# A change to a kernel

A Trainium2 kernel in Tile. Each change is traced through the code before it is run; then its result is given, and at the end why.

## The inputs

From the reference program:

~~~python
D_MODEL = 2048
BATCH = 1
SEQ = 256
DEPTH = 2
HEAD_DIM = 128
BRANCH_HEADS = 4
BRANCH_WIDTH = BRANCH_HEADS * HEAD_DIM
N_BRANCH = 4
A_KV_HEADS = 2
A_HALF_WINDOW = 128
B_WIN_ROWS = 8
B_WIN_COLS = 16
C_PATTERNS = ((128, 1), (512, 4), (2048, 16))
C_GROUPS = len(C_PATTERNS)
C_KV_HEADS = BRANCH_HEADS
D_KV_HEADS = 2
GRID_W = 64
ROPE_THETA = 10000.0
Q_BLOCK = 128
NORM_EPS = 1e-6
F32 = jnp.float32
IN_SPLITS = (
    BRANCH_WIDTH, A_KV_HEADS * HEAD_DIM, A_KV_HEADS * HEAD_DIM, BRANCH_WIDTH,
    BRANCH_WIDTH, BRANCH_WIDTH, BRANCH_WIDTH, BRANCH_WIDTH,
    C_GROUPS * BRANCH_WIDTH, C_KV_HEADS * HEAD_DIM, C_KV_HEADS * HEAD_DIM, BRANCH_WIDTH,
    BRANCH_WIDTH, D_KV_HEADS * HEAD_DIM, D_KV_HEADS * HEAD_DIM, BRANCH_WIDTH,
    N_BRANCH * D_MODEL,
)
IN_WIDTH = sum(IN_SPLITS)
IN_OFFSETS = tuple(int(o) for o in np.cumsum(IN_SPLITS)[:-1])
kernel_name = 'hybrid_gated_four_mixer_encoder'
_drawn_inputs = setup_inputs
def setup_inputs(seed: int = 0) -> dict:
    key = jax.random.key(seed)
    ks = jax.random.split(key, 11)
    nrm = jax.random.normal
    return {
        'x': nrm(ks[0], (BATCH, SEQ, D_MODEL), F32),
        'norm_g': 1.0 + 0.02 * nrm(ks[1], (DEPTH, D_MODEL), F32),
        'w_in': nrm(ks[2], (DEPTH, D_MODEL, IN_WIDTH), F32) * D_MODEL ** -0.5,
        'gate_b': 0.1 * nrm(ks[3], (DEPTH, N_BRANCH, D_MODEL), F32),
        'a_sink': 0.5 * nrm(ks[4], (DEPTH, BRANCH_HEADS), F32),
        'b_rpb': 0.1 * nrm(ks[5], (DEPTH, BRANCH_HEADS, 2 * B_WIN_ROWS - 1, 2 * B_WIN_COLS - 1), F32),
        'd_q_norm': 1.0 + 0.02 * nrm(ks[6], (DEPTH, HEAD_DIM), F32),
        'd_k_norm': 1.0 + 0.02 * nrm(ks[7], (DEPTH, HEAD_DIM), F32),
        'w_branch': nrm(ks[8], (DEPTH, N_BRANCH, BRANCH_WIDTH, D_MODEL), F32) * BRANCH_WIDTH ** -0.5,
        'w_out': nrm(ks[9], (DEPTH, D_MODEL, D_MODEL), F32) * D_MODEL ** -0.5,
        'final_norm_g': 1.0 + 0.02 * nrm(ks[10], (D_MODEL,), F32),
    }
def setup_inputs(seed=0):
    import zlib
    import numpy as np
    out = dict(_drawn_inputs(seed))
    spreads = {}
    factors = {'norm_g': 8.0,
     'gate_b': 8.0,
     'a_sink': 8.0,
     'b_rpb': 6.749,
     'd_q_norm': 8.0,
     'd_k_norm': 8.0,
     'final_norm_g': 2.865}
    for name, (base, spread) in spreads.items():
        noise = np.random.default_rng([zlib.crc32(name.encode()), seed]).standard_normal(out[name].shape)
        drawn = base * np.exp(spread * noise) if base else spread * noise
        out[name] = __import__('jax').numpy.asarray(drawn.astype(out[name].dtype))
    for name, factor in factors.items():
        out[name] = (out[name] * factor).astype(out[name].dtype)
    return out
~~~

## The kernel

This version passes the check below.

~~~python
from contextlib import ExitStack
import numpy as np
import concourse.bass as bass
import concourse.tile as tile
from concourse import mybir
from concourse._compat import with_exitstack
F32 = mybir.dt.float32
F32R = mybir.dt.float32r
BF16 = mybir.dt.bfloat16
AF = mybir.ActivationFunctionType
ALU = mybir.AluOpType
AX = mybir.AxisListType
PSUM = bass.MemoryType.PSUM
P = 128
SEQ = 256
D = 2048
KT = D // P
DEPTH = 2
HD = 128
GRID_W = 64
ROWS = SEQ // GRID_W
EPS = 1e-6
SCALE = HD ** -0.5
NEG = -1e30
NSUB = 640
OFF = {"aq": 0, "ak": 512, "av": 768, "az": 1024, "bq": 1536, "bk": 2048, "bv": 2560, "bz": 3072,
       "cq": 3584, "ck": 5120, "cv": 5632, "cz": 6144, "dq": 6656, "dk": 7168, "dv": 7424, "dz": 7680,
       "g": 8192}
BR = "ABCD"
TOK = (np.arange(SEQ) % 64) * 4 + np.arange(SEQ) // 64
DPERM = np.r_[0:32, 64:96, 32:64, 96:128]
def unit_list(layer):
    u = []
    def proj(*names):
        u.extend(("M", n, 0) for n in names)
    def gates(x):
        for n in range(4):
            u.append(("G", x, n))
            u.append(("R", x, n))
    proj("ck", "cv", "cq0", "cq1", "cq2", "cz")
    proj("akdk", "avdv", "aq", "az")
    gates("C")
    proj("dq", "dz")
    gates("A")
    proj("bk", "bv", "bq", "bz")
    gates("D")
    gates("B")
    for n in range(4):
        u.append(("P", "o", n))
    return u
def unit_subs(kind):
    return 2 if kind == "R" else 8
def sub_list(layer):
    subs = [(ui, si) for ui, (kind, _, _) in enumerate(unit_list(layer)) for si in range(unit_subs(kind))]
    if layer == 0:
        subs.remove((1, 0))
        subs.insert(1, (1, 0))
    return subs
@with_exitstack
def encoder_kernel(ctx: ExitStack, tc: tile.TileContext, a: dict, out: bass.AP):
    nc = tc.nc
    LD = 4
    LS = 2
    NBUSY = 8
    const = ctx.enter_context(tc.tile_pool(name="const", bufs=1))
    per = ctx.enter_context(tc.tile_pool(name="per", bufs=1))
    stp = ctx.enter_context(tc.tile_pool(name="stp", bufs=13))
    wpool = ctx.enter_context(tc.tile_pool(name="wpool", bufs=4))
    wk = ctx.enter_context(tc.tile_pool(name="wk", bufs=2))
    sm = ctx.enter_context(tc.tile_pool(name="sm", bufs=3))
    ps_main = ctx.enter_context(tc.tile_pool(name="ps_main", bufs=2, space=PSUM))
    ps_sc = ctx.enter_context(tc.tile_pool(name="ps_sc", bufs=2, space=PSUM))
    ps_tp = ctx.enter_context(tc.tile_pool(name="ps_tp", bufs=2, space=PSUM))
    uid = [0]
    def nm(s):
        uid[0] += 1
        return f"{s}_{uid[0]}"
    def st(dt=F32):
        return stp.tile([P, 4, SEQ], dt, tag="st", name=nm("st"))
    def f32(ap):
        return ap.bitcast(F32)
    raw_q = {}
    wstate = {}
    def dma_w(j):
        if j < NSUB:
            t = wpool.tile([P, 1024], F32, tag="raw", name=nm("raw"))
            nc.sync.dma_start(t, a["w"][j])
            raw_q[j] = t
    def split_w(j):
        if j < NSUB:
            raw = raw_q.pop(j)
            hi = wpool.tile([P, 1024], F32R, tag="whi", name=nm("whi"), bufs=3)
            lo = wpool.tile([P, 1024], F32R, tag="wlo", name=nm("wlo"), bufs=3)
            for c in (slice(0, 512), slice(512, 1024)) if j == 0 else (slice(0, 1024),):
                halves(raw[:, c], hi[:, c], lo[:, c])
            wstate[j] = (hi, lo)
    NV = DEPTH * (KT + 4)
    x0 = st().rearrange("p a b -> p (a b)")[:, 0:NV + 2 * SEQ]
    vec = const.tile([P, NV], F32, name="vec")
    xT = {0: x0[:, NV:].rearrange("p (k t) -> p k t", k=2)}
    xm = [per.tile([P, 2, 512], F32, name=f"xm{n}") for n in range(4)]
    def dma_x(i):
        if 0 < i < 8:
            xT[i] = st()[:, 0:2, :]
            nc.sync.dma_start(xT[i], a["x"][:, 2 * i:2 * i + 2, :])
    nc.sync.dma_start(x0, a["x0"])
    raw_q[0] = wpool.tile([P, 1024], F32, tag="raw", name=nm("raw"))
    for q in range(2):
        c = slice(q * 512, (q + 1) * 512)
        nc.sync.dma_start(raw_q[0][:, c], a["w"][0][:, c])
    dma_w(1)
    for j in range(2, LD):
        dma_x(j - 1)
        dma_w(j)
    ones = const.tile([P, P], F32, name="ones")
    nc.vector.memset(ones, 1.0)
    warm = const.tile([P, 1], F32, name="warm")
    zero = const.tile([P, 1], F32, name="zero")
    def sqrt_table(col):
        nc.scalar.activation(warm, col, AF.Sqrt)
        nc.vector.tensor_scalar(zero, warm, -1.0, None, ALU.is_lt)
    sqrt_table(ones[:, 0:1])
    busy = ps_sc.tile([P, 512], F32, tag="sc", name=nm("busy"))
    for i in range(NBUSY):
        nc.tensor.matmul(busy[:, 0:P], ones, ones, start=True, stop=True)
    nc.vector.tensor_copy(vec, x0[:, 0:NV])
    g_sb = vec[:, 0:DEPTH * KT].rearrange("p (l k) -> p l k", l=DEPTH)
    sink = vec[:, DEPTH * KT:].rearrange("p (l h) -> p l h", l=DEPTH)
    nsink = const.tile([P, DEPTH, 4], F32, name="nsink")
    nc.vector.tensor_scalar(nsink, sink, -1.0, None, ALU.mult)
    tab = const.tile([P, 640], F32, name="tab")
    ident = tab[:, 0:128]
    cos1, sin1 = (tab[:, c:c + 256].rearrange("p (b d) -> p b d", b=2) for c in (128, 384))
    msk = const.tile([P, 1664], BF16, name="msk")
    cmask = msk[:, 0:1024].rearrange("p (b m) -> p b m", b=2)
    amask = msk[:, 1024:1536].rearrange("p (b m) -> p b m", b=2)
    bmask = msk[:, 1536:1664].rearrange("p (b m) -> p b m", b=2)
    def squares(ss, n, blk):
        s = wk.tile([P, 512], F32, tag="t2", name=nm("sq"))
        nc.scalar.activation(s, xm[n][:, blk, :], AF.Square, accum_out=ss[:, blk, n:n + 1])
        return s
    def rsqrt(v, n, tag):
        s = sm.tile([P, n], F32, tag="rs" + tag, name=nm("rs"))
        y = sm.tile([P, n], F32, tag="ry" + tag, name=nm("ry"))
        nc.scalar.activation(s, v, AF.Sqrt, bias=zero)
        nc.vector.reciprocal(y, s)
        nc.vector.scalar_tensor_tensor(s, y, -0.5, y, op0=ALU.mult, op1=ALU.mult)
        nc.vector.tensor_tensor(s, s, v, op=ALU.mult)
        nc.vector.scalar_tensor_tensor(y, s, 1.5, y, op0=ALU.add, op1=ALU.mult)
        return y
    hs = {}
    def h_tile(n):
        hs[n] = per.tile([P, 2, 4, SEQ], F32R, tag=f"h{n}", name=nm("h"))
        return hs[n]
    def h_split(layer, kt, x):
        t = hs[kt // 4][:, :, kt % 4, :]
        g = g_sb[:, layer, kt:kt + 1] if layer else x0[:, kt:kt + 1]
        halves(x, t[:, 0, :], t[:, 1, :], g)
    def mm3(o, ah, al, bh, bl, start, stop):
        nc.tensor.matmul(o, ah, bh, start=start, stop=False)
        nc.tensor.matmul(o, ah, bl, start=False, stop=False)
        nc.tensor.matmul(o, al, bh, start=False, stop=stop)
    def mm_m(outs, hi, lo, sh, sl, kt0, nk, lo_last=False):
        h3 = hi.rearrange("p (k m) -> p k m", k=2)
        l3 = lo.rearrange("p (k m) -> p k m", k=2)
        for k in range(2 if lo_last else 0):
            kt = kt0 + k
            for a, b in ((sh, h3), (sl, h3), (sh, l3)):
                for blk, o in outs:
                    nc.tensor.matmul(o, a(kt)[:, blk * P:(blk + 1) * P], b[:, k, :],
                                     start=kt == 0 and a is sh and b is h3, stop=kt == nk - 1 and b is l3)
        for k in range(0 if lo_last else 2):
            kt = kt0 + k
            for blk, o in outs:
                s = slice(blk * P, (blk + 1) * P)
                mm3(o, sh(kt)[:, s], sl(kt)[:, s], h3[:, k, :], l3[:, k, :], kt == 0, kt == nk - 1)
    S = {}
    def layer_stats(layer, ss):
        t = sm.tile([P, 2, 2], F32, tag="ssp", name=nm("ssp"))
        v = sm.tile([P, 2], F32, tag="ssv", name=nm("ssv"))
        nc.vector.tensor_tensor(t, ss[:, :, 0:2], ss[:, :, 2:4], op=ALU.add)
        nc.vector.tensor_tensor(v, t[:, :, 0], t[:, :, 1], op=ALU.add)
        nc.vector.tensor_scalar(v, v, 1.0 / D, EPS, ALU.mult, ALU.add)
        S["rc"] = rsqrt(v, 2, "x")
        ev = sm.tile([P, 2], F32, tag="ev", name=nm("ev"))
        nc.vector.tensor_scalar(ev, v, EPS, None, ALU.mult)
        S["ev"] = ev
        S["rcq"] = sm.tile([P, 2], F32, tag="rcq", name=nm("rcq"))
        nc.vector.tensor_scalar(S["rcq"], S["rc"], SCALE, None, ALU.mult)
    def d_tables(layer, w):
        t = wk.tile([P, 2, 2, 2, HD], F32, tag="u", name=nm("dx"), bufs=1)
        nc.sync.dma_start(t[:, 0].rearrange("p t b d -> p (t b d)"), a["tabx"])
        g = t[:, 1, 0, 0, :]
        nc.sync.dma_start(g, a["dn"][layer, w].partition_broadcast(P))
        o = sm.tile([P, 2, 2, HD], F32, tag="dt", name=nm("dt"), bufs=1)
        for i, c, c2, n in ((0, 0, 0, HD), (1, 0, 64, 64), (1, 64, 0, 64)):
            nc.vector.tensor_tensor(o[:, i, :, c:c + n], t[:, 0, i, :, c:c + n],
                                    g[:, c2:c2 + n].unsqueeze(1).to_broadcast([P, 2, n]), op=ALU.mult)
        S["dt"] = o[:, 0], o[:, 1]
    def rope(ps, dst, blk, cos, sin, scale=None):
        n = ps.shape[-1]
        t = wk.tile([P, 512], F32, tag="t1", name=nm("t1"), bufs=1)[:, 0:n]
        u, o, t3 = (y.rearrange("p (h d) -> p h d", d=HD) for y in (ps, dst, t))
        def mul(out, x, tb, c, w):
            y = tb[:, blk, c:c + w].unsqueeze(1).to_broadcast([P, n // HD, w])
            if scale is None:
                nc.vector.tensor_tensor(out, x, y, op=ALU.mult)
            else:
                nc.vector.scalar_tensor_tensor(out, x, scale, y, op0=ALU.mult, op1=ALU.mult)
        mul(o, u, cos, 0, HD)
        for c in (0, 64):
            mul(t3[:, :, c:c + 64], u[:, :, 64 - c:128 - c], sin, c, 64)
        nc.vector.tensor_tensor(dst, dst, t, op=ALU.add)
    def halves(u, hi, lo, scale=None):
        if scale is None:
            nc.scalar.activation(hi, u, AF.Copy)
            nc.vector.tensor_tensor(lo, u, f32(hi), op=ALU.subtract)
        else:
            nc.scalar.activation(hi, u, AF.Copy, scale=scale)
            nc.vector.scalar_tensor_tensor(lo, u, scale, f32(hi), op0=ALU.mult, op1=ALU.subtract)
    def ev_v(ps, key):
        S[key] = [vview(st(F32R)), vview(st(F32R))]
        for blk in range(2):
            hi, lo = (t[:, blk, :] for t in S[key])
            halves(ps[:, blk, :], hi, lo, S["rc"][:, blk:blk + 1])
    def vview(t):
        return t.rearrange("p a b -> p (a b)").rearrange("p (k m) -> p k m", k=2)
    def turn(u, dst, post, done=None):
        x = u.rearrange("p b (h d) -> p h b d", d=HD)
        y = dst.rearrange("p h (b t) -> p h b t", b=2)
        def f(c):
            for a in range(0, P, 32):
                nc.vector.transpose(y[c:c + 32, :, :, a:a + 32], x[a:a + 32, :, :, c:c + 32])
            if c == 96 and done:
                done()
        post.extend(lambda c=c: f(c) for c in range(0, P, 32))
    def ev_M(layer, name, ps, post):
        rc = [S["rcq" if name[1] == "q" and name[0] != "d" else "rc"][:, blk:blk + 1] for blk in range(2)]
        x, kind = name[0].upper(), name[1]
        if kind == "v":
            ev_v(ps, {"avdv": "avdv", "bv": "Bv", "cv": "Cv"}[name])
            if x == "B":
                b_mask()
            return
        u = wk.tile([P, 2, 512], F32, tag="u", name=nm("u"), bufs=1)
        key = x + name[1:]
        for blk in range(2):
            p, o = ps[:, blk, :], u[:, blk, :]
            if kind == "z":
                s = wk.tile([P, 512], F32, tag="t2", name=nm("zs"))
                nc.scalar.activation(s, p, AF.Sigmoid, scale=rc[blk])
                nc.vector.scalar_tensor_tensor(o, p, rc[blk], s, op0=ALU.mult, op1=ALU.mult)
            elif x == "B":
                nc.scalar.activation(o, p, AF.Copy, scale=rc[blk])
            elif x == "C" or name == "aq":
                rope(p, o, blk, cos1, sin1, rc[blk])
            elif name == "akdk":
                rope(p[:, 0:256], o[:, 0:256], blk, cos1, sin1, rc[blk])
                d_squares(p[:, 256:512], 4, blk)
                if blk == 0:
                    S["dku"] = per.tile([P, 2, 256], F32, tag="dku", name=nm("dku"))
                rope(p[:, 256:512], S["dku"][:, blk, :], blk, *S["dt"])
            else:
                d_squares(p, 0, blk)
                rope(p, o, blk, *S["dt"])
        if name == "akdk":
            k_pair("A", u[:, :, 0:256], post)
        elif x == "C" or kind == "z":
            S[key] = st()
            turn(u, S[key], post)
        else:
            S[key + "h"], S[key + "l"] = st(F32R), st(F32R)
            if x == "D":
                d_norms()
                k_pair("D", S["dku"], post)
            turn_split(u, S[key + "h"], S[key + "l"], post)
    def turned(n=4):
        return wk.tile([P, 4, SEQ], F32, tag="T", name=nm("T"), bufs=1)[:, 0:n, :]
    def turn_split(u, hi, lo, post):
        t = turned(hi.shape[1])
        turn(u, t, post, lambda: halves(t, hi, lo))
    def k_pair(x, u, post):
        t = st(F32R)
        S[x + "kh"], S[x + "kl"] = t[:, 0:2, :], t[:, 2:4, :]
        turn_split(u, S[x + "kh"], S[x + "kl"], post)
    def d_squares(p, c, blk):
        n = p.shape[-1] // HD
        if c == 4 and blk == 0:
            S["dv"] = sm.tile([P, 2, 6], F32, tag="dv", name=nm("dv"))
        s = wk.tile([P, 512], F32, tag="t2", name=nm("dsq"))[:, 0:n * HD]
        nc.scalar.activation(s, p, AF.Square)
        nc.vector.tensor_reduce(S["dv"][:, blk, c:c + n], s.rearrange("p (h d) -> p h d", d=HD), axis=AX.X, op=ALU.add)
    def d_norms():
        dv = S["dv"]
        for blk in range(2):
            nc.vector.tensor_scalar(dv[:, blk, :], dv[:, blk, :], 1.0 / HD, S["ev"][:, blk:blk + 1], ALU.mult, ALU.add)
        f = rsqrt(dv.rearrange("p b h -> p (b h)"), 12, "d").rearrange("p (b h) -> p b h", b=2)
        fq = sm.tile([P, 2, 4], F32, tag="fq", name=nm("fq"))
        nc.vector.tensor_scalar(fq, f[:, :, 0:4], SCALE, None, ALU.mult)
        S["fq"] = fq
        for blk in range(2):
            for h in range(2):
                k = S["dku"][:, blk, h * HD:(h + 1) * HD]
                nc.vector.tensor_scalar(k, k, f[:, blk, 4 + h:5 + h], None, ALU.mult)
    def head_v(x, h):
        if x == "A":
            return S["avdv"], (h // 2) * HD
        if x == "D":
            return S["avdv"], 256 + (h // 2) * HD
        return S[x + "v"], h * HD
    def attn_slots(x, layer):
        items = [(h, blk) for h in range(4) for blk in range(2)]
        I = {}
        H = {}
        def s1(t):
            h, blk = items[t]
            qs = slice(blk * P, (blk + 1) * P)
            sc = ps_sc.tile([P, 512], F32, tag="sc", name=nm("sc"))
            if x == "C":
                kt = S["Ck"][:, h, :]
                nc.tensor.matmul(sc[:, 0:SEQ], S["Cq0"][:, h, qs], kt, start=True, stop=True)
                nc.tensor.matmul(sc[:, 256:384], S["Cq1"][:, h, qs], kt[:, qs], start=True, stop=True)
                nc.tensor.matmul(sc[:, 384:512], S["Cq2"][:, h, qs], kt[:, qs], start=True, stop=True)
            else:
                kv = h // 2 if x in "AD" else h
                mm3(sc[:, 0:SEQ], S[x + "qh"][:, h, qs], S[x + "ql"][:, h, qs], S[x + "kh"][:, kv, :],
                    S[x + "kl"][:, kv, :], True, True)
            I[t] = {"sc": sc}
        def s2(t):
            h, blk = items[t]
            it = I[t]
            n = 512 if x == "C" else SEQ
            sc = it["sc"]
            mx = sm.tile([P, 1], F32, tag="mx", name=nm("mx"))
            ng = sm.tile([P, 1], F32, tag="ng", name=nm("ng"))
            den = sm.tile([P, 1], F32, tag="den", name=nm("den"))
            p = wk.tile([P, 512], F32, tag="p", name=nm("p"), bufs=3)
            if x == "D":
                f = S["fq"][:, blk, h:h + 1]
                nc.vector.tensor_reduce(mx, sc[:, 0:n], axis=AX.X, op=ALU.max)
                nc.vector.tensor_scalar(ng, mx, -1.0, f, ALU.mult, ALU.mult)
                nc.scalar.activation(p[:, 0:n], sc[:, 0:n], AF.Exp, bias=ng, scale=f, accum_out=den)
            else:
                if x == "A":
                    m = amask[:, blk, :]
                elif x == "C":
                    m = cmask[:, blk, :]
                else:
                    m = S[f"bias{blk}"][:, h, :]
                if x == "B":
                    nc.vector.tensor_tensor_reduce(
                        out=p[:, 0:n].rearrange("p (j m) -> p j m", j=4), in0=sc[:, 0:n].rearrange("p (j m) -> p j m", j=4),
                        in1=m.rearrange("p (m j) -> p j m", j=4), op0=ALU.add, op1=ALU.max, scale=1.0, scalar=-3e38,
                        accum_out=mx)
                else:
                    nc.vector.tensor_tensor_reduce(out=p[:, 0:n], in0=sc[:, 0:n], in1=m, op0=ALU.add, op1=ALU.max,
                                                   scale=1.0, scalar=-3e38, accum_out=mx)
                if x == "A":
                    nc.vector.tensor_scalar(ng, mx, -1.0, nsink[:, layer, h:h + 1], ALU.mult, ALU.min)
                else:
                    nc.vector.tensor_scalar(ng, mx, -1.0, None, ALU.mult)
                nc.scalar.activation(p[:, 0:n], p[:, 0:n], AF.Exp, bias=ng, scale=1.0, accum_out=den)
            if x == "A":
                es = sm.tile([P, 1], F32, tag="es", name=nm("es"))
                nc.scalar.activation(es, sink[:, layer, h:h + 1], AF.Exp, bias=ng, scale=1.0)
                it["es"] = es
            it["p"], it["den"] = p, den
        def s3(t):
            h, blk = items[t]
            it = I[t]
            p, den = it["p"], it["den"]
            if x == "A":
                nc.vector.tensor_tensor(den, den, it["es"], op=ALU.add)
            if x == "C":
                own = p[:, blk * P:(blk + 1) * P]
                nc.vector.tensor_tensor(p[:, 256:384], p[:, 256:384], p[:, 384:512], op=ALU.add)
                nc.vector.tensor_tensor(own, own, p[:, 256:384], op=ALU.add)
            rd = sm.tile([P, 1], F32, tag="rd", name=nm("rd"))
            nc.vector.reciprocal(rd, den)
            nc.vector.tensor_scalar(p[:, 0:SEQ], p[:, 0:SEQ], rd, None, ALU.mult)
        def s4(t):
            h, blk = items[t]
            it = I.pop(t)
            if blk == 0:
                H[h] = ps_tp.tile([P, 2, SEQ], F32, tag="tp", name=nm("tp"))
            for k in range(2):
                nc.tensor.transpose(H[h][:, k, blk * P:(blk + 1) * P], it["p"][:, k * P:(k + 1) * P], ident)
        def s5(h):
            hi = wk.tile([P, 2, SEQ], F32R, tag="pth", name=nm("pth"))
            lo = wk.tile([P, 2, SEQ], F32R, tag="ptl", name=nm("ptl"))
            halves(H.pop(h), hi, lo)
            H[h] = hi, lo
        def s6(h):
            (vh, vl), vo = head_v(x, h)
            vs = slice(vo, vo + HD)
            y = ps_tp.tile([P, SEQ], F32, tag="tp", name=nm("y"))
            ph, pl = H.pop(h)
            for k in range(2):
                mm3(y, vh[:, k, vs], vl[:, k, vs], ph[:, k, :], pl[:, k, :], k == 0, k == 1)
            H[h] = y
        def s7(h):
            if h == 0:
                S[x + "yh"] = st(F32R)
                S[x + "yl"] = st(F32R)
            yz = wk.tile([P, SEQ], F32, tag="yz", name=nm("yz"), bufs=1)
            nc.vector.tensor_tensor(yz, H.pop(h), S[x + "z"][:, h, :], op=ALU.mult)
            halves(yz, S[x + "yh"][:, h, :], S[x + "yl"][:, h, :])
        n = len(items)
        slots = []
        for t in range(n + 7):
            ops = []
            for lag, fn in ((3, s4), (2, s3), (1, s2), (0, s1)):
                if 0 <= t - lag < n:
                    ops.append((fn, t - lag))
            for lag, fn in ((6, s7), (5, s6), (4, s5)):
                i = t - lag
                if 0 <= i < n and items[i][1] == 1:
                    ops.append((fn, items[i][0]))
            slots.append(ops)
        return slots
    def b_bias(layer):
        for blk in range(2):
            t = st()
            S[f"bias{blk}"] = t
            for jl in range(2):
                j = 2 * blk + jl
                for r in range(ROWS):
                    src = bass.AP(a["rpb"].tensor, ((layer * ROWS + r) * GRID_W + j) * 16 * 127 + 63 - j,
                                  [[4 * 16 * 127 - 4, 16], [127, 16], [1, GRID_W]])
                    p0 = jl * 64 + r * 16
                    nc.sync.dma_start(t[p0:p0 + 16].rearrange("p a b -> p (a b)").rearrange("p (a b) -> p a b", a=16), src)
    def b_mask():
        for blk in range(2):
            t = S[f"bias{blk}"].rearrange("p a b -> p (a b)").rearrange("p (a b) -> p a b", a=16)
            nc.vector.tensor_tensor(t, t, bmask[:, blk, :].unsqueeze(1).to_broadcast([P, 16, GRID_W]), op=ALU.add)
    def ev_gate(layer, x, n, ps):
        b = BR.index(x)
        gb = S.pop("gb")
        G = wk.tile([P, 2, 512], F32, tag="G", name=nm("G"), bufs=1)
        for blk in range(2):
            nc.vector.scalar_tensor_tensor(G[:, blk, :], ps[:, blk, :], S["rc"][:, blk:blk + 1], gb,
                                           op0=ALU.mult, op1=ALU.add)
        nc.scalar.activation(G, G, AF.Sigmoid)
        S["G"] = G
    def ev_branch(x, n, ps, post):
        G = S.pop("G")
        if x == "C":
            S[f"m{n}"] = per.tile([P, 2, 512], F32, tag=f"m{n}", name=nm("m"))
        m = S[f"m{n}"]
        for blk in range(2):
            o = m if x == "C" else G
            nc.vector.tensor_tensor(o[:, blk, :], ps[:, blk, :], G[:, blk, :], op=ALU.mult)
        if x != "C":
            nc.vector.tensor_tensor(m, m, G, op=ALU.add)
        if x == "B":
            S[f"mh{n}"], S[f"ml{n}"] = st(F32R), st(F32R)
            turn_split(m, S[f"mh{n}"], S[f"ml{n}"], post)
    def ev_out(n, ps, post):
        nc.vector.tensor_tensor(xm[n], ps, xm[n], op=ALU.add)
        for blk in range(2):
            s = squares(F["ss"], n, blk)
        if n == 0:
            sqrt_table(s[:, 0:1])
        h_tile(n)
        t = turned()
        def split():
            for c in range(4):
                h_split(1, 4 * n + c, t[:, c, :])
        turn(xm[n], t, post, split)
    F = {}
    def new_sums():
        F["ss"] = sm.tile([P, 2, 4], F32, tag="ss", name=nm("ss"))
    def fin_start():
        for h in range(2):
            F[h] = st().rearrange("p a b -> p (a b)")
            nc.sync.dma_start(F[h], a["fg"][0:1, h * 1024:(h + 1) * 1024].partition_broadcast(P))
        F["x"] = {}
    def ev_last(n, blk, ps):
        x = xm[n][:, blk, :]
        ss = F["ss"]
        nc.vector.tensor_tensor(x, ps, x, op=ALU.add)
        s = squares(ss, n, blk)
        if n == 0:
            sqrt_table(s[:, 0:1])
        o = x if n < 3 else wk.tile([P, 512], F32, tag="p", name=nm("xo"), bufs=3)
        nc.vector.scalar_tensor_tensor(o, x, -0.5, F[n // 2][:, (n % 2) * 512:(n % 2 + 1) * 512],
                                       op0=ALU.mult, op1=ALU.mult)
        F["x"][n, blk] = o
        if n == 2:
            t = sm.tile([P, 1], F32, tag=f"sv{blk}", name=nm("sv"), bufs=1)
            F["v", blk] = t
            nc.vector.tensor_tensor(t, ss[:, blk, 0:1], ss[:, blk, 1:2], op=ALU.add)
            nc.vector.tensor_tensor(t, t, ss[:, blk, 2:3], op=ALU.add)
            nc.vector.tensor_scalar(t, t, 1.0 / D, EPS, ALU.mult, ALU.add)
        if n == 3:
            y, v, r = (sm.tile([P, 1], F32, tag=f"f{k}{blk}", name=nm("f"), bufs=1) for k in "yvr")
            nc.scalar.activation(y, ss[:, blk, 3:4], AF.Sqrt, scale=1.0 / D, bias=F["v", blk])
            nc.vector.scalar_tensor_tensor(v, ss[:, blk, 3:4], 1.0 / D, F["v", blk], op0=ALU.mult, op1=ALU.add)
            nc.vector.reciprocal(y, y)
            nc.vector.scalar_tensor_tensor(r, y, v, y, op0=ALU.mult, op1=ALU.mult)
            nc.vector.scalar_tensor_tensor(r, r, -3.0, y, op0=ALU.add, op1=ALU.mult)
            for m in range(4):
                t = F["x"][m, blk]
                if m == 1:
                    nc.scalar.activation(t, t, AF.Copy, scale=r)
                else:
                    nc.vector.tensor_scalar(t, t, r, None, ALU.mult)
                (nc.scalar if m == 1 else nc.sync).dma_start(out[:, blk, m * 512:(m + 1) * 512], t)
    def h_tiles(i):
        if i < 8:
            for c in range(2):
                h_split(0, 2 * i + c, xT[i][:, c, :])
    def dma_xm(n):
        nc.sync.dma_start(xm[n], a["xm"][:, :, n * 512:(n + 1) * 512])
    def first_squares(n):
        for blk in range(2):
            squares(F["ss"], n, blk)
    new_sums()
    for n in range(4):
        h_tile(n)
    h_tiles(0)
    split_w(0)
    split_w(1)
    h_tiles(1)
    early = {3: lambda: nc.sync.dma_start(tab, a["tab"]),
             24: lambda: nc.sync.dma_start(msk, a["msk"]),
             **{4 + n: lambda n=n: dma_xm(n) for n in range(4)},
             **{8 + n: lambda n=n: first_squares(n) for n in range(4)}}
    side = []
    post = []
    late = []
    held = []
    j = 0
    for layer in range(DEPTH):
        final = layer + 1 == DEPTH
        units = unit_list(layer)
        opened = {}
        for ui, si in sub_list(layer):
            kind, name, i = units[ui]
            nsub = unit_subs(kind)
            alone = final and (kind, i) == ("P", 3)
            if si == 0:
                if kind == "G":
                    b = BR.index(name)
                    gb = wk.tile([P, 512], F32, tag="gb", name=nm("gb"), bufs=1)
                    nc.sync.dma_start(gb, a["gate_b"][layer, b:b + 1, i * 512:(i + 1) * 512].partition_broadcast(P))
                    S["gb"] = gb
                if name == "bk":
                    b_bias(layer)
                if (kind, i) == ("P", 0):
                    new_sums()
                    if final:
                        fin_start()
                ps = ps_main.tile([P, 2, 512], F32, tag="main", name=nm("ps"))
                outs = [(blk, ps[:, blk, :]) for blk in range(2)]
                if alone:
                    outs[1] = 1, ps_main.tile([P, 2, 512], F32, tag="main", name=nm("ps"))[:, 1, :]
                if kind == "R":
                    yh, yl = S[name + "yh"], S[name + "yl"]
                    sh, sl = (lambda k: yh[:, k, :]), (lambda k: yl[:, k, :])
                elif kind == "P":
                    sh, sl = (lambda k, h=h: S[f"m{h}{k // 4}"][:, k % 4, :] for h in "hl")
                else:
                    sh, sl = (lambda k, h=h: hs[k // 4][:, h, k % 4, :] for h in range(2))
                opened[ui] = ps, outs, sh, sl
            ps, outs, sh, sl = opened[ui]
            nk = 2 * nsub
            if (name, si) in (("akdk", 5), ("dq", 5)):
                d_tables(layer, int(name == "akdk"))
            dma_x(j + LD - 1)
            dma_w(j + LD)
            h_tiles(j + LS - 1)
            split_w(j + LS)
            if j in early:
                early[j]()
            if j == 11:
                layer_stats(0, F["ss"])
                ev_M(*held.pop())
            hi, lo = wstate.pop(j)
            half = alone and si >= 5
            mm_m(outs[:1] if half else outs, hi, lo, sh, sl, 2 * si, nk, j == 0)
            if half:
                late.append((hi, lo, si))
            for f in post[:1]:
                f()
            del post[:1]
            if si == nsub - 1:
                if kind == "M" and "rc" not in S:
                    held.append((layer, name, ps, post))
                elif kind == "M":
                    ev_M(layer, name, ps, post)
                elif kind == "G":
                    ev_gate(layer, name, i, ps)
                elif kind == "R":
                    ev_branch(name, i, ps, post)
                elif not final:
                    ev_out(i, ps, post)
                    if i == 3:
                        layer_stats(1, F["ss"])
                else:
                    ev_last(i, 0, outs[0][1])
                    for h, l, s in late:
                        mm_m(outs[1:], h, l, sh, sl, 2 * s, nk)
                    ev_last(i, 1, outs[1][1])
                if kind == "M" and name[1:] == "z":
                    x = name[0].upper()
                    for s in attn_slots(x, layer):
                        side.append(s)
                        if x == "C":
                            side.append([])
            if side:
                for fn, arg in side.pop(0):
                    fn(arg)
            j += 1
        assert final or not side
def _tiles(w):
    return w.reshape(-1, 2, P, 512).transpose(0, 2, 1, 3).reshape(-1, P, 1024)
def _columns(name):
    if name in ("akdk", "avdv"):
        parts = [(name[0:2], 0, 256), (name[2:4], 0, 256)]
    elif name[1] == "q" and name[0] == "c":
        parts = [("cq", 512 * int(name[2]), 512)]
    else:
        parts = [(name, 0, 512)]
    cols = []
    for n, o, w in parts:
        c = np.arange(OFF[n] + o, OFF[n] + o + w)
        if n in ("dq", "dk"):
            c = c.reshape(-1, HD)[:, DPERM].reshape(-1)
        cols.append(c)
    return cols
def _weights(w_in, w_branch, w_out):
    out = np.empty((NSUB, P, 1024), w_in.dtype)
    j = 0
    for layer in range(DEPTH):
        wi = w_in[layer]
        tiles = []
        for kind, name, i in unit_list(layer):
            if kind == "M":
                w = np.concatenate([wi[:, c] for c in _columns(name)], 1)
            elif kind == "G":
                o = OFF["g"] + BR.index(name) * D + i * 512
                w = wi[:, o:o + 512]
            elif kind == "R":
                w = w_branch[layer, BR.index(name)][:, i * 512:(i + 1) * 512]
            else:
                w = w_out[layer][:, i * 512:(i + 1) * 512]
            tiles.append(_tiles(w))
        for ui, si in sub_list(layer):
            out[j] = tiles[ui][si]
            j += 1
    assert j == NSUB
    return out
def _cols(v):
    return np.ascontiguousarray(np.moveaxis(v.reshape(*v.shape[:-1], KT, P), -1, 0))
def _constants():
    f = np.float32
    def ang(pos, half):
        inv = np.power(10000.0, -(np.arange(half) / half)).astype(f)
        return pos.astype(f)[:, None] * inv[None, :]
    a1 = ang(TOK, 64)
    ax = np.concatenate([ang(TOK // GRID_W, 32), ang(TOK % GRID_W, 32)], 1)
    c = {}
    for key, an in (("1", a1), ("x", ax)):
        for fn, tb in (("cos", np.tile(np.cos(an), 2)), ("sin", np.concatenate([-np.sin(an), np.sin(an)], 1))):
            c[fn + key] = tb.reshape(2, P, HD).transpose(1, 0, 2).reshape(P, 2 * HD)
    q, k = TOK[:, None], TOK[None, :]
    am = np.where(np.abs(q - k) <= 128, 0.0, NEG)
    g1 = np.where(np.abs(q - k) <= 64, 0.0, NEG)
    g2 = np.where(q % 4 == k % 4, 0.0, NEG)
    g3 = np.where(q % 16 == k % 16, 0.0, NEG)
    cm = np.empty((P, 2, 512))
    bm = np.empty((P, 2, GRID_W))
    col = np.arange(GRID_W)
    for b in range(2):
        s = slice(b * P, (b + 1) * P)
        cm[:, b] = np.concatenate([g1[s], g2[s, s], g3[s, s]], 1)
        start = np.clip(TOK[s] % GRID_W - 8, 0, GRID_W - 16)[:, None]
        bm[:, b] = np.where((col[None] >= start) & (col[None] < start + 16), 0.0, NEG)
    am = am.reshape(2, P, SEQ).transpose(1, 0, 2)
    t = {"tab": [np.eye(P), c["cos1"], c["sin1"]], "tabx": [c["cosx"], c["sinx"]],
         "msk": [cm.reshape(P, -1), am.reshape(P, -1), bm.reshape(P, -1)]}
    dt = {"tab": f, "tabx": f, "msk": mybir.dt.np(BF16)}
    return {n: np.ascontiguousarray(np.concatenate(v, 1).astype(dt[n])) for n, v in t.items()}
def _layout(x, norm_g, w_in, gate_b, a_sink, b_rpb, d_q_norm, d_k_norm, w_branch, w_out, final_norm_g):
    arr = {"w": _weights(w_in, w_branch, w_out)}
    arr["x"] = _cols(x[0][TOK]).transpose(0, 2, 1)
    arr["gate_b"] = gate_b
    arr["fg"] = final_norm_g.reshape(1, D)
    arr["x0"] = np.concatenate([_cols(norm_g).reshape(P, -1), np.broadcast_to(a_sink.reshape(1, -1), (P, DEPTH * 4)),
                                arr["x"][:, 0:2].reshape(P, -1)], 1)
    arr["xm"] = x[0][TOK].reshape(2, P, D).transpose(1, 0, 2)
    arr["dn"] = np.stack([d_q_norm[:, DPERM], d_k_norm[:, DPERM]], 1)[:, :, None]
    pad = np.pad(b_rpb, ((0, 0), (0, 0), (0, 0), (48, 48)), mode="edge")
    rows = np.stack([pad[:, :, 7 - r:11 - r] for r in range(ROWS)], 1)
    arr["rpb"] = np.broadcast_to(rows.reshape(DEPTH, ROWS, 1, 16, 127), (DEPTH, ROWS, GRID_W, 16, 127))
    arr = {n: np.ascontiguousarray(v) for n, v in arr.items()}
    arr.update(_constants())
    return arr
def kernel(**inputs):
    import concourse.bacc as bacc
    from concourse.bass_utils import run_bass_kernel_spmd
    arrays = _layout(**{n: np.asarray(v) for n, v in inputs.items()})
    nc = bacc.Bacc("TRN2", target_bir_lowering=False, num_devices=1)
    a = {n: nc.dram_tensor(n, v.shape, mybir.dt.from_np(v.dtype), kind="ExternalInput").ap()
         for n, v in arrays.items()}
    o = nc.dram_tensor("out", (P, 2, D), F32, kind="ExternalOutput").ap()
    with tile.TileContext(nc) as tc:
        encoder_kernel(tc, a, o)
    r = run_bass_kernel_spmd(nc, [arrays], core_ids=[0])
    res = r.results[0]["out"]
    y = np.empty((1, SEQ, D), res.dtype)
    y[0, TOK] = res.transpose(1, 0, 2).reshape(SEQ, D)
    return y
~~~

## The check

Each version is built for the chip and then run in the instruction-level simulator with its race detector on. The run must end, and the outputs must be finite and agree with the reference within bounds. A version can fail by a data race, a semaphore race, a deadlock, NaN or inf, wrong values, a read of memory that it has not written, or a refusal by the build. The simulator fills memory that was never written with NaN and refuses most reads of bytes that still belong to an earlier tile. Tile gives a tile its slot at its first write; tiles of one tag take their slots in the order in which the code first writes them, while other ready work may be reordered; a deadlock over slots is found when the kernel is built. The race detector takes semaphore waits and drains, with what follows from them, as order. Queue order serves between TensorE's matmuls and transposes, except in the row-tile case below; on another engine it does not order a compute instruction's write after an earlier compute instruction's read, whatever the distance. It also counts as data races, when nothing orders them, two engines on one PSUM bank and 32-partition quadrant, reads included; two matmuls from different row tiles of one tiling mode into one bank and quadrant; and two Pool instructions in which different Q7 cores both read or both write the same 16 partitions, the cores being counted from each operand's start partition. A wait on an engine's compute instruction covers its earlier compute instructions. Most reads of SBUF or PSUM bytes last written under another tensor's name are refused, padding included.

## Change 1, to the kernel above

~~~diff
--- before.py
+++ after.py
@@ -61,7 +61,7 @@
     nc = tc.nc
     LD = 4
     LS = 2
-    NBUSY = 8
+    NBUSY = 10
     const = ctx.enter_context(tc.tile_pool(name="const", bufs=1))
     per = ctx.enter_context(tc.tile_pool(name="per", bufs=1))
     stp = ctx.enter_context(tc.tile_pool(name="stp", bufs=13))
@@ -81,9 +81,13 @@
         return ap.bitcast(F32)
     raw_q = {}
     wstate = {}
-    def dma_w(j):
+    def hold(t, after):
+        if after is not None:
+            nc.gpsimd.tensor_copy(t[:, 0:1], after)
+    def dma_w(j, after=None):
         if j < NSUB:
             t = wpool.tile([P, 1024], F32, tag="raw", name=nm("raw"))
+            hold(t, after)
             nc.sync.dma_start(t, a["w"][j])
             raw_q[j] = t
     def split_w(j):
@@ -92,26 +96,31 @@
             hi = wpool.tile([P, 1024], F32R, tag="whi", name=nm("whi"), bufs=3)
             lo = wpool.tile([P, 1024], F32R, tag="wlo", name=nm("wlo"), bufs=3)
             for c in (slice(0, 512), slice(512, 1024)) if j == 0 else (slice(0, 1024),):
-                halves(raw[:, c], hi[:, c], lo[:, c])
+                last = halves(raw[:, c], hi[:, c], lo[:, c])
             wstate[j] = (hi, lo)
+            return last
+        return None
     NV = DEPTH * (KT + 4)
     x0 = st().rearrange("p a b -> p (a b)")[:, 0:NV + 2 * SEQ]
     vec = const.tile([P, NV], F32, name="vec")
     xT = {0: x0[:, NV:].rearrange("p (k t) -> p k t", k=2)}
     xm = [per.tile([P, 2, 512], F32, name=f"xm{n}") for n in range(4)]
-    def dma_x(i):
+    def dma_x(i, after=None):
         if 0 < i < 8:
             xT[i] = st()[:, 0:2, :]
+            hold(xT[i][:, 0, :], after)
             nc.sync.dma_start(xT[i], a["x"][:, 2 * i:2 * i + 2, :])
     nc.sync.dma_start(x0, a["x0"])
     raw_q[0] = wpool.tile([P, 1024], F32, tag="raw", name=nm("raw"))
     for q in range(2):
         c = slice(q * 512, (q + 1) * 512)
         nc.sync.dma_start(raw_q[0][:, c], a["w"][0][:, c])
-    dma_w(1)
-    for j in range(2, LD):
-        dma_x(j - 1)
-        dma_w(j)
+    dma_w(1, x0[:, 0:1])
+    dma_x(1, raw_q[0][:, 0:1])
+    dma_w(2, raw_q[0][:, 512:513])
+    dma_x(2, raw_q[1][:, 0:1])
+    dma_w(3, xT[1][:, 0, 0:1])
+    assert LD == 4
     ones = const.tile([P, P], F32, name="ones")
     nc.vector.memset(ones, 1.0)
     warm = const.tile([P, 1], F32, name="warm")
@@ -213,11 +222,10 @@
         nc.vector.tensor_tensor(dst, dst, t, op=ALU.add)
     def halves(u, hi, lo, scale=None):
         if scale is None:
-            nc.scalar.activation(hi, u, AF.Copy)
-            nc.vector.tensor_tensor(lo, u, f32(hi), op=ALU.subtract)
-        else:
-            nc.scalar.activation(hi, u, AF.Copy, scale=scale)
-            nc.vector.scalar_tensor_tensor(lo, u, scale, f32(hi), op0=ALU.mult, op1=ALU.subtract)
+            return (nc.scalar.activation(hi, u, AF.Copy),
+                    nc.vector.tensor_tensor(lo, u, f32(hi), op=ALU.subtract))
+        return (nc.scalar.activation(hi, u, AF.Copy, scale=scale),
+                nc.vector.scalar_tensor_tensor(lo, u, scale, f32(hi), op0=ALU.mult, op1=ALU.subtract))
     def ev_v(ps, key):
         S[key] = [vview(st(F32R)), vview(st(F32R))]
         for blk in range(2):
@@ -225,15 +233,27 @@
             halves(ps[:, blk, :], hi, lo, S["rc"][:, blk:blk + 1])
     def vview(t):
         return t.rearrange("p a b -> p (a b)").rearrange("p (k m) -> p k m", k=2)
-    def turn(u, dst, post, done=None):
-        x = u.rearrange("p b (h d) -> p h b d", d=HD)
+    def turn(u, dst, post, done=None, step=3):
+        n = u.shape[-1]
+        t = wk.tile([P, 2, 512], F32, tag="T", name=nm("T"), bufs=1)[:, :, 0:n]
+        x = t.rearrange("p b (h d) -> p h b d", d=HD)
         y = dst.rearrange("p h (b t) -> p h b t", b=2)
-        def f(c):
-            for a in range(0, P, 32):
-                nc.vector.transpose(y[c:c + 32, :, :, a:a + 32], x[a:a + 32, :, :, c:c + 32])
-            if c == 96 and done:
+        moves = [(c, a) for c in range(0, P, 32) for a in range(0, P, 32)]
+        def f(k):
+            if k == 0:
+                nc.vector.transpose(t, u)
+            for c, a in moves[k * step:(k + 1) * step]:
+                nc.scalar.activation(y[c:c + 32, :, :, a:a + 32], x[a:a + 32, :, :, c:c + 32], AF.Copy)
+            if (k + 1) * step >= len(moves) and done:
                 done()
-        post.extend(lambda c=c: f(c) for c in range(0, P, 32))
+        post.extend(lambda k=k: f(k) for k in range(-(-len(moves) // step)))
+    def turn_split(u, tmp, hi, lo, post, step=3):
+        t = tmp.rearrange("p (h t) -> p h t", t=SEQ)
+        turn(u, t, post, lambda: halves(t, hi, lo), step)
+    def k_pair(x, u, tmp, post, step=3):
+        t = st(F32R)
+        S[x + "kh"], S[x + "kl"] = t[:, 0:2, :], t[:, 2:4, :]
+        turn_split(u, tmp, S[x + "kh"], S[x + "kl"], post, step)
     def ev_M(layer, name, ps, post):
         rc = [S["rcq" if name[1] == "q" and name[0] != "d" else "rc"][:, blk:blk + 1] for blk in range(2)]
         x, kind = name[0].upper(), name[1]
@@ -264,7 +284,7 @@
                 d_squares(p, 0, blk)
                 rope(p, o, blk, *S["dt"])
         if name == "akdk":
-            k_pair("A", u[:, :, 0:256], post)
+            k_pair("A", u[:, :, 0:256], u[:, 0, :], post)
         elif x == "C" or kind == "z":
             S[key] = st()
             turn(u, S[key], post)
@@ -272,17 +292,10 @@
             S[key + "h"], S[key + "l"] = st(F32R), st(F32R)
             if x == "D":
                 d_norms()
-                k_pair("D", S["dku"], post)
-            turn_split(u, S[key + "h"], S[key + "l"], post)
+                k_pair("D", S["dku"], S["dku"].rearrange("p b m -> p (b m)"), post, 4)
+            turn_split(u, u.rearrange("p b m -> p (b m)"), S[key + "h"], S[key + "l"], post, 4 if x == "D" else 3)
     def turned(n=4):
         return wk.tile([P, 4, SEQ], F32, tag="T", name=nm("T"), bufs=1)[:, 0:n, :]
-    def turn_split(u, hi, lo, post):
-        t = turned(hi.shape[1])
-        turn(u, t, post, lambda: halves(t, hi, lo))
-    def k_pair(x, u, post):
-        t = st(F32R)
-        S[x + "kh"], S[x + "kl"] = t[:, 0:2, :], t[:, 2:4, :]
-        turn_split(u, S[x + "kh"], S[x + "kl"], post)
     def d_squares(p, c, blk):
         n = p.shape[-1] // HD
         if c == 4 and blk == 0:
@@ -454,7 +467,7 @@
             nc.vector.tensor_tensor(m, m, G, op=ALU.add)
         if x == "B":
             S[f"mh{n}"], S[f"ml{n}"] = st(F32R), st(F32R)
-            turn_split(m, S[f"mh{n}"], S[f"ml{n}"], post)
+            turn_split(m, m.rearrange("p b m -> p (b m)"), S[f"mh{n}"], S[f"ml{n}"], post, 6)
     def ev_out(n, ps, post):
         nc.vector.tensor_tensor(xm[n], ps, xm[n], op=ALU.add)
         for blk in range(2):
@@ -462,11 +475,11 @@
         if n == 0:
             sqrt_table(s[:, 0:1])
         h_tile(n)
-        t = turned()
+        t = wk.tile([P, 4, SEQ], F32, tag="u", name=nm("u"), bufs=1)
         def split():
             for c in range(4):
                 h_split(1, 4 * n + c, t[:, c, :])
-        turn(xm[n], t, post, split)
+        turn(xm[n], t, post, split, 6)
     F = {}
     def new_sums():
         F["ss"] = sm.tile([P, 2, 4], F32, tag="ss", name=nm("ss"))
@@ -511,6 +524,7 @@
             for c in range(2):
                 h_split(0, 2 * i + c, xT[i][:, c, :])
     def dma_xm(n):
+        hold(xm[n][:, 0, :], xT[min(n + 5, 7)][:, 0, 0:1])
         nc.sync.dma_start(xm[n], a["xm"][:, :, n * 512:(n + 1) * 512])
     def first_squares(n):
         for blk in range(2):
@@ -521,9 +535,11 @@
     h_tiles(0)
     split_w(0)
     split_w(1)
-    h_tiles(1)
-    early = {3: lambda: nc.sync.dma_start(tab, a["tab"]),
-             24: lambda: nc.sync.dma_start(msk, a["msk"]),
+    def dma_const(t, name, after):
+        hold(t, after)
+        nc.sync.dma_start(t, a[name])
+    early = {3: lambda: dma_const(tab, "tab", xT[4][:, 0, 0:1]),
+             24: lambda: dma_const(msk, "msk", xm[3][:, 0, 0:1]),
              **{4 + n: lambda n=n: dma_xm(n) for n in range(4)},
              **{8 + n: lambda n=n: first_squares(n) for n in range(4)}}
     side = []
@@ -543,6 +559,8 @@
                 if kind == "G":
                     b = BR.index(name)
                     gb = wk.tile([P, 512], F32, tag="gb", name=nm("gb"), bufs=1)
+                    if (layer, name, i) == (0, "C", 0):
+                        hold(gb, xm[3][:, 0, 0:1])
                     nc.sync.dma_start(gb, a["gate_b"][layer, b:b + 1, i * 512:(i + 1) * 512].partition_broadcast(P))
                     S["gb"] = gb
                 if name == "bk":
@@ -570,7 +588,7 @@
             dma_x(j + LD - 1)
             dma_w(j + LD)
             h_tiles(j + LS - 1)
-            split_w(j + LS)
+            behind = split_w(j + LS)
             if j in early:
                 early[j]()
             if j == 11:
@@ -578,39 +596,41 @@
                 ev_M(*held.pop())
             hi, lo = wstate.pop(j)
             half = alone and si >= 5
-            mm_m(outs[:1] if half else outs, hi, lo, sh, sl, 2 * si, nk, j == 0)
+            mm_m(outs[:1] if half else outs, hi, lo, sh, sl, 2 * si, nk, j < 4)
             if half:
                 late.append((hi, lo, si))
-            for f in post[:1]:
-                f()
-            del post[:1]
-            if si == nsub - 1:
-                if kind == "M" and "rc" not in S:
-                    held.append((layer, name, ps, post))
-                elif kind == "M":
-                    ev_M(layer, name, ps, post)
-                elif kind == "G":
-                    ev_gate(layer, name, i, ps)
-                elif kind == "R":
-                    ev_branch(name, i, ps, post)
-                elif not final:
-                    ev_out(i, ps, post)
-                    if i == 3:
-                        layer_stats(1, F["ss"])
-                else:
-                    ev_last(i, 0, outs[0][1])
-                    for h, l, s in late:
-                        mm_m(outs[1:], h, l, sh, sl, 2 * s, nk)
-                    ev_last(i, 1, outs[1][1])
-                if kind == "M" and name[1:] == "z":
-                    x = name[0].upper()
-                    for s in attn_slots(x, layer):
-                        side.append(s)
-                        if x == "C":
+            with ExitStack() as order:
+                for ins in behind or ():
+                    order.enter_context(tc.issue_after(ins.ins))
+                for f in post[:1]:
+                    f()
+                del post[:1]
+                if si == nsub - 1:
+                    if kind == "M" and "rc" not in S:
+                        held.append((layer, name, ps, post))
+                    elif kind == "M":
+                        ev_M(layer, name, ps, post)
+                    elif kind == "G":
+                        ev_gate(layer, name, i, ps)
+                    elif kind == "R":
+                        ev_branch(name, i, ps, post)
+                    elif not final:
+                        ev_out(i, ps, post)
+                        if i == 3:
+                            layer_stats(1, F["ss"])
+                    else:
+                        ev_last(i, 0, outs[0][1])
+                        for h, l, s in late:
+                            mm_m(outs[1:], h, l, sh, sl, 2 * s, nk)
+                        ev_last(i, 1, outs[1][1])
+                    if kind == "M" and name[1:] == "z":
+                        x = name[0].upper()
+                        for s in attn_slots(x, layer):
+                            side.append(s)
                             side.append([])
-            if side:
-                for fn, arg in side.pop(0):
-                    fn(arg)
+                if side:
+                    for fn, arg in side.pop(0):
+                        fn(arg)
             j += 1
         assert final or not side
 def _tiles(w):
~~~

### Trace

1. The diff in order.
 - `NBUSY` 10: two more warm-up matmuls into the `busy` tile of `ps_sc`.
 - `hold(t, after)`: a Pool `tensor_copy` into one column of a tile before its DMA. Used for `raw` 1 to 3, `xT` 1 and 2, `xm`, `tab`, `msk` (bf16) and the first `gb`.
 - `split_w` and `halves` return their last ACT and DVE instructions.
 - `turn`: one whole-tile DVE transpose into tag `T`, then 16 ACT copies, in 6, 4 or 3 posts.
 - `turn_split` and `k_pair` take a `tmp`: `u`, `dku` or `m`. `ev_out` takes its temporary from tag `u`.
 - The preloop `h_tiles(1)` is gone.
 - `lo_last` holds for j < 4.
 - `issue_after` wraps posts, evacuations and attention slots.
 - Every attention slot is followed by an empty one, not only for C.

2. `hold` operands. `nc.gpsimd.tensor_copy(t[:, 0:1], after)` touches only SBUF, [128,1] to [128,1], starting at partition 0 on both sides, so each core keeps its own 16 partitions. `msk` is bf16 and the source is fp32, so that copy casts. It is a one-column write at an aligned start.

3. Who writes each `after`? `x0[:, 0:1]`: the `x0` DMA, earlier. `raw_q[0]` columns 0 and 512: its two half DMAs. `raw_q[1]` and `xT[1]`: the preceding calls, and nothing is popped before `split_w`. `tab` at j=3 reads `xT[4]`, loaded by `dma_x(j+3)` at j=1. `dma_xm(n)` at j=4+n reads `xT[5]`, 6, 7, 7; `dma_x(7)` is traced at j=4, before j=6. `msk` and the C gate read `xm[3]`, loaded at j=7. Each read is of written bytes under that name. The DMA overwrites the held column: a Pool-then-DMA write pair that Tile's dependency history puts a semaphore on.

4. Do longer `xT` lives fill `st`? `x0` and `xT` 1 to 7 make 8 of 13, the last read being at j=7. The next `st` write follows `ck`'s evacuation at j=11. Closed.

5. Is the removed `h_tiles(1)` missed? The loop calls `h_tiles(j + LS - 1)`, which is `h_tiles(1)` at j=0. Layer 0 runs (0,0), (1,0), (0,1); kt 2 and 3 are first needed at j=2. In general (0,si) runs at j=si+1 and its split was at j=si-1. The old call was a repeat.

6. `lo_last` for j = 1, 2, 3. j=1 is `cv` si 0: kt 0 with `sh` and `h3` carries `start`, first for each of its two banks. j=2 and 3 are `ck` kt 2 to 5: no start, no stop since nk=16. Each `blk` has its own 2 KiB bank, so no start clears the other's bits. Same products in a new order.

7. `turn` arithmetic. The Trainium skill's VectorE page says its transpose gives independently transposed 32×32 blocks. So t[a+i, b, h, c+j] = u[a+j, b, h, c+i]. The ACT copy gives y[c+p, h, b, a+q] = t[a+p, b, h, c+q] = u[a+q, b, h, c+p]. The old line wrote the same element. Shapes: y and x slices are both [32, h, 2, 32], with three free dims. For `akdk`, n=256, `T[:, :, 0:256]` has h=2. ACT starts at partitions 0, 32, 64, 96 and moves between quadrants; both operands are plain fp32 SBUF. Whether the builder takes a [128,2,512] transpose in one instruction is not printed; the old form was also multi-dimensional.

8. Writing back into the source. `akdk`: `tmp = u[:, 0, :]`, viewed [128,2,256]; `u` was read wholly into `T` at k=0 before any copy lands, and the 16 moves cover all 512 columns, so `halves` reads no unwritten part although `u[:, 0, 256:512]` held nothing. `dku` and `m` likewise are read at k=0 only. DVE read then ACT write is a dependency Tile orders.

9. Post counts: step 3 gives 6 posts, with `done` at k=5 (18 >= 16, while k=4 gives 15). Step 4 gives 4, step 6 gives 3; `done` runs once. `dq` queues 4+4=8. Posts run before the evacuation of the last sub, so `dz`'s 8 subs consume all 8 before a new `u`. The two `T` tiles of `dq` are first written at posts 0 and 4, after the first's last read at post 3. No slot cycle.

10. Tag `u` against `d_tables`, at si=5 before that sub's post. In `akdk` si=5, `cz`'s sixth post is still ahead. Does it need `u`? Its destination is `S["Cz"]` in `st` and its later reads are of `T`; `u` was read at k=0. Closed. Before `dq` si=5, the last posts are `az`'s, long done. `ev_out` uses `u` for 3 posts, done before the evacuation of the next P unit or `ck`.

11. Consumers. B's R 3 queues 3 posts, run at P0 subs 0 to 2; `mh3` is first read at si=6. `ev_out(3)` fills `h3` by layer 1's `ck` sub 2, read at si=6. `bq`'s halves come 6 subs on, attention after 8. z tiles take 6 posts; `s7` first runs at slot 7, sub 14.

12. Attention at half pace: 15 slots plus 15 empties = 30 subs. C has akdk to az, 32; A has gates C, 40; D has gates A, 40; B has gates D, 40. All finish before their R units, and `assert final or not side` holds.

13. `st` count under the new pace. C: k, v, q, z are 7. At sub 14 the four q/k tiles die with `s1(7)`, traced before `s7`; adding Ak, y and avdv gives 8. A in gates C: Cy 2, Ak 1, avdv 2, Aq 2, Az 1 = 8, at most 10 with Ay. D peaks likewise at 10. B: Dy 2, bias 2, k 2, v 2, q 2, z 1 = 11; before By's two, k, q and bias0 are dead, giving 8. Gates B: By 2 plus 8 = 10. Final: 8 plus F 2. Never above 13.

14. `issue_after`: could an edge close a cycle? `behind` is the split for j+2, traced before the block. It waits for `raw` j+2 and for the `whi` slot of j-1, freed by the matmuls of j-1, all traced earlier. Edges point backwards only. PE work in the block is on another engine. At the end `split_w` returns None and `behind or ()` is empty. `.ins` on a returned instruction is not printed elsewhere; that is the builder's interface and unknown here.

15. Space: `T` and `u` stay 4096 bytes per partition; nothing grows. Two more `busy` matmuls rewrite the same bank in TensorE order.

16. Weighing. No fault followed from the traced lines. The riskiest new access is the in-place return into `u`, `dku` and `m`, closed by `nc.vector.transpose(t, u)` at k=0, which takes the whole source first. What remains is acceptance of the wide transpose and of `issue_after(ins.ins)`. The forecast is a pass.

Verdict before the run: it passes the check (chance of passing: 83 in 100).

### Result

The version passed the check.

## Why change 1 passed

A near version read memory that it had not written, or went out of bounds:

~~~text
RuntimeError: Attempt to read data for sbuf tensor st_660_3316 (id: 624) accessed memory that's potentially conflicting with
  - st_93_548 (line 79, id: 106)
~~~

From that version to this one:

~~~diff
--- before.py
+++ after.py
@@ -251,8 +251,8 @@
         t = tmp.rearrange("p (h t) -> p h t", t=SEQ)
         turn(u, t, post, lambda: halves(t, hi, lo), step)
-    def k_pair(x, u, tmp, post):
+    def k_pair(x, u, tmp, post, step=3):
         t = st(F32R)
         S[x + "kh"], S[x + "kl"] = t[:, 0:2, :], t[:, 2:4, :]
-        turn_split(u, tmp, S[x + "kh"], S[x + "kl"], post)
+        turn_split(u, tmp, S[x + "kh"], S[x + "kl"], post, step)
     def ev_M(layer, name, ps, post):
         rc = [S["rcq" if name[1] == "q" and name[0] != "d" else "rc"][:, blk:blk + 1] for blk in range(2)]
@@ -293,6 +293,6 @@
             if x == "D":
                 d_norms()
-                k_pair("D", S["dku"], S["dku"].rearrange("p b m -> p (b m)"), post)
-            turn_split(u, u.rearrange("p b m -> p (b m)"), S[key + "h"], S[key + "l"], post)
+                k_pair("D", S["dku"], S["dku"].rearrange("p b m -> p (b m)"), post, 4)
+            turn_split(u, u.rearrange("p b m -> p (b m)"), S[key + "h"], S[key + "l"], post, 4 if x == "D" else 3)
     def turned(n=4):
         return wk.tile([P, 4, SEQ], F32, tag="T", name=nm("T"), bufs=1)[:, 0:n, :]
~~~

The tightest place is D attention's first read of `S["Dqh"]` and `S["Dql"]`. One post runs per sub (`for f in post[:1]`). `dq` queues its posts at its last sub, and `dz` has 8 subs. At the last sub of `dz` the code runs a post, then `ev_M`, then `side.pop(0)`, whose `s1(0)` reads both q tiles. Only `done`, in the last post, writes them through `halves(t, hi, lo)`.

With the arguments `post, 4` and `4 if x == "D" else 3`, the 16 moves take 4 posts each, so 4 + 4 = 8. The eighth runs in that same sub, ahead of `s1(0)`: no sub to spare.

In the near version both calls used step 3: 6 + 6 = 12 posts, with `done` four subs after `s1(0)`. The q tiles were then read before any write. The message reports a read of `st_660_3316` in memory that `st_93_548` had held. The first number in a name is the count of `nm` calls: counted through layer 0, 660 is the `st` call for `S["Dqh"]`, the first tile that `s1(0)` reads in its `mm3`, and 93 is the second tile of `S["Cv"]`. Dk's `done` was the sixth post, in time. The code sets the order, and the check's rule refuses such a read. Other q tiles have 6 posts in 8 subs.

On a chip. No chip run of this version is shown, and a pass in the simulator leaves that open.

The trace in hindsight. The forecast was right. Step 9 decided it: "so `dz`'s 8 subs consume all 8" is the true count. It tied that count to a new `u`, however, and step 11 checked `bq` and the z tiles but left out `dq`, so the D read with no sub to spare was never named. Step 16 ranked the in-place return as riskiest; the near version's run points to the D posts instead. The pass settles, for this build and simulator, the doubts in steps 7 and 14: the wide `nc.vector.transpose(t, u)` and `issue_after(ins.ins)` were accepted. Those two steps rested on builder behaviour that is not printed.

To carry over. When a change splits deferred work into more pieces, run one per loop trip, count the trips from queueing to the first consumer of the last piece's output, and do so for every user of the queue, especially where two jobs are queued together.
